# Sliding-window attention: all four head groups transpose their probabilities by DMA, with a reworked interleaving against the projections

A Trainium2 kernel in Tile, reviewed for correctness before it was run.

## The reference

~~~python
import jax, jax.numpy as jnp
from jax import lax
import numpy as np
D_MODEL = 2048
BATCH = 1
SEQ = 256
DEPTH = 2
RMS_EPS = 1e-5
HEAD_DIM = 64
SWA_Q_HEADS = (D_MODEL // 2) // HEAD_DIM
SWA_GQA_RATIO = 4
SWA_KV_HEADS = SWA_Q_HEADS // SWA_GQA_RATIO
SWA_GROUP = SWA_Q_HEADS // SWA_KV_HEADS
WINDOW = 128
BLOCK = 128
MLSTM_HEADS = 4
MLSTM_V_DIM = (D_MODEL // 2) // MLSTM_HEADS
MLSTM_QK_DIM = MLSTM_V_DIM // 2
MLSTM_CHUNK = 128
GATE_SOFTCAP = 15.0
FOX_HEAD_DIM = 128
FOX_HEADS = D_MODEL // FOX_HEAD_DIM
FOX_BLOCK = 128
FFN_HIDDEN = -(-(8 * D_MODEL) // (3 * 256)) * 256
EVEN_SIZES = (SWA_Q_HEADS * HEAD_DIM, SWA_KV_HEADS * HEAD_DIM, SWA_KV_HEADS * HEAD_DIM,
              MLSTM_HEADS * MLSTM_QK_DIM, MLSTM_HEADS * MLSTM_QK_DIM,
              MLSTM_HEADS * MLSTM_V_DIM, MLSTM_HEADS * MLSTM_V_DIM,
              MLSTM_HEADS, MLSTM_HEADS)
EVEN_IN = sum(EVEN_SIZES)
EVEN_MIX = SWA_Q_HEADS * HEAD_DIM + MLSTM_HEADS * MLSTM_V_DIM
FOX_SIZES = (FOX_HEADS * FOX_HEAD_DIM, FOX_HEADS * FOX_HEAD_DIM, FOX_HEADS * FOX_HEAD_DIM, FOX_HEADS)
FOX_IN = sum(FOX_SIZES)
FOX_MIX = FOX_HEADS * FOX_HEAD_DIM
kernel_name = "hybrid_swa_mlstm_fox_trunk"
def rms_norm(x, g):
    xf = x.astype(jnp.float32)
    y = xf * lax.rsqrt(jnp.mean(xf * xf, axis=-1, keepdims=True) + RMS_EPS)
    return (y * g.astype(jnp.float32)).astype(x.dtype)
def split_cols(t, sizes):
    out, start = [], 0
    for s in sizes:
        out.append(t[..., start:start + s])
        start += s
    return out
def softcap(t):
    return GATE_SOFTCAP * jnp.tanh(t / GATE_SOFTCAP)
def alibi_slopes(n):
    return 2.0 ** (-8.0 * jnp.arange(1, n + 1, dtype=jnp.float32) / n)
def sliding_window_attention(q, k, v, sinks):
    B, S = q.shape[0], q.shape[1]
    nb = S // BLOCK
    qb = q.reshape(B, nb, BLOCK, SWA_KV_HEADS, SWA_GROUP, HEAD_DIM)
    def band(t):
        tb = t.reshape(B, nb, BLOCK, SWA_KV_HEADS, HEAD_DIM)
        prev = jnp.concatenate([jnp.zeros_like(tb[:, :1]), tb[:, :-1]], axis=1)
        return jnp.concatenate([prev, tb], axis=2)
    kb, vb = band(k), band(v)
    qi = jnp.arange(BLOCK)[:, None] + BLOCK
    kj = jnp.arange(2 * BLOCK)[None, :]
    dist = qi - kj
    key_abs = (jnp.arange(nb)[:, None, None] - 1) * BLOCK + kj
    valid = (dist >= 0) & (dist < WINDOW) & (key_abs >= 0)
    slopes = alibi_slopes(SWA_Q_HEADS).reshape(SWA_KV_HEADS, SWA_GROUP, 1, 1)
    scores = jnp.einsum('bnqhgd,bnkhd->bnhgqk', qb, kb,
                        preferred_element_type=jnp.float32) * (HEAD_DIM ** -0.5)
    scores = scores - slopes * dist.astype(jnp.float32)
    scores = jnp.where(valid[:, None, None], scores, -jnp.inf)
    sink = sinks.astype(jnp.float32).reshape(SWA_KV_HEADS, SWA_GROUP, 1, 1)
    m = jnp.maximum(jnp.max(scores, axis=-1, keepdims=True), sink)
    p = jnp.exp(scores - m)
    probs = p / (jnp.sum(p, axis=-1, keepdims=True) + jnp.exp(sink - m))
    out = jnp.einsum('bnhgqk,bnkhd->bnqhgd', probs.astype(v.dtype), vb)
    return out.reshape(B, S, SWA_Q_HEADS * HEAD_DIM)
def mlstm_chunkwise(q, k, v, i_pre, f_pre):
    B, S = q.shape[0], q.shape[1]
    L = MLSTM_CHUNK
    nc = S // L
    H = MLSTM_HEADS
    f32 = jnp.float32
    def chunks(t):
        return jnp.transpose(t.reshape(B, nc, L, H, -1), (0, 3, 1, 2, 4)).astype(f32)
    def gchunks(t):
        return jnp.transpose(t.reshape(B, nc, L, H), (0, 3, 1, 2))
    qc = chunks(q) * (MLSTM_QK_DIM ** -0.5)
    kc, vc = chunks(k), chunks(v)
    log_i = gchunks(i_pre)
    log_f = jax.nn.log_sigmoid(gchunks(f_pre))
    b = jnp.cumsum(log_f, axis=-1)
    b_last = b[..., -1]
    a = b_last[..., None] - b + log_i
    a_max = jnp.max(a, axis=-1)
    w = jnp.exp(a - a_max[..., None])
    dC = jnp.einsum('bhcl,bhcld,bhcle->bhcde', w, kc, vc)
    dn = jnp.einsum('bhcl,bhcld->bhcd', w, kc)
    def step(carry, xs):
        C, n, m = carry
        dC_c, dn_c, bl, am = xs
        m_new = jnp.maximum(bl + m, am)
        decay = jnp.exp(bl + m - m_new)
        scale = jnp.exp(am - m_new)
        C_new = decay[..., None, None] * C + scale[..., None, None] * dC_c
        n_new = decay[..., None] * n + scale[..., None] * dn_c
        return (C_new, n_new, m_new), (C, n, m)
    init = (jnp.zeros((B, H, MLSTM_QK_DIM, MLSTM_V_DIM), f32),
            jnp.zeros((B, H, MLSTM_QK_DIM), f32),
            jnp.zeros((B, H), f32))
    xs = (jnp.moveaxis(dC, 2, 0), jnp.moveaxis(dn, 2, 0),
          jnp.moveaxis(b_last, 2, 0), jnp.moveaxis(a_max, 2, 0))
    _, (C_prev, n_prev, m_prev) = lax.scan(step, init, xs)
    C_prev = jnp.moveaxis(C_prev, 0, 2)
    n_prev = jnp.moveaxis(n_prev, 0, 2)
    m_prev = jnp.moveaxis(m_prev, 0, 2)
    causal = jnp.tril(jnp.ones((L, L), dtype=bool))
    log_D = b[..., :, None] - b[..., None, :] + log_i[..., None, :]
    log_D = jnp.where(causal, log_D, -jnp.inf)
    g = b + m_prev[..., None]
    m_t = jnp.maximum(g, jnp.max(log_D, axis=-1))
    D = jnp.exp(log_D - m_t[..., None])
    inter = jnp.exp(g - m_t)
    qk = jnp.einsum('bhctd,bhcsd->bhcts', qc, kc) * D
    num = jnp.einsum('bhcts,bhcse->bhcte', qk, vc) + \
        inter[..., None] * jnp.einsum('bhctd,bhcde->bhcte', qc, C_prev)
    den = jnp.sum(qk, axis=-1) + inter * jnp.einsum('bhctd,bhcd->bhct', qc, n_prev)
    h = num / jnp.maximum(jnp.abs(den), jnp.exp(-m_t))[..., None]
    return jnp.transpose(h, (0, 2, 3, 1, 4)).reshape(B, S, H, MLSTM_V_DIM)
def swa_mlstm_mixer(xn, w_in, w_out, sinks, b_i, b_f, head_gain):
    B, S = xn.shape[0], xn.shape[1]
    proj = xn @ w_in
    q_s, k_s, v_s, q_m, k_m, v_m, o_m, i_m, f_m = split_cols(proj, EVEN_SIZES)
    attn = sliding_window_attention(q_s.reshape(B, S, SWA_Q_HEADS, HEAD_DIM),
                                    k_s.reshape(B, S, SWA_KV_HEADS, HEAD_DIM),
                                    v_s.reshape(B, S, SWA_KV_HEADS, HEAD_DIM), sinks)
    i_pre = softcap(i_m.astype(jnp.float32) + b_i.astype(jnp.float32))
    f_pre = softcap(f_m.astype(jnp.float32) + b_f.astype(jnp.float32))
    h = mlstm_chunkwise(q_m.reshape(B, S, MLSTM_HEADS, MLSTM_QK_DIM),
                        k_m.reshape(B, S, MLSTM_HEADS, MLSTM_QK_DIM),
                        v_m.reshape(B, S, MLSTM_HEADS, MLSTM_V_DIM), i_pre, f_pre)
    h = rms_norm(h, head_gain.reshape(MLSTM_HEADS, MLSTM_V_DIM))
    o = jax.nn.sigmoid(o_m.astype(jnp.float32)).reshape(B, S, MLSTM_HEADS, MLSTM_V_DIM)
    mem = (o * h).astype(xn.dtype).reshape(B, S, MLSTM_HEADS * MLSTM_V_DIM)
    return jnp.concatenate([attn.astype(xn.dtype), mem], axis=-1) @ w_out
def forgetting_attention_mixer(xn, w_in, b_f, w_out):
    B, S = xn.shape[0], xn.shape[1]
    nb = S // FOX_BLOCK
    proj = xn @ w_in
    q, k, v, f = split_cols(proj, FOX_SIZES)
    to_heads = lambda t: jnp.transpose(t.reshape(B, S, FOX_HEADS, FOX_HEAD_DIM), (0, 2, 1, 3))
    q, k, v = to_heads(q), to_heads(k), to_heads(v)
    log_f = jax.nn.log_sigmoid(f.astype(jnp.float32) + b_f.astype(jnp.float32))
    c = jnp.transpose(jnp.cumsum(log_f, axis=1), (0, 2, 1))
    q_blocks = jnp.moveaxis(q.reshape(B, FOX_HEADS, nb, FOX_BLOCK, FOX_HEAD_DIM), 2, 0)
    c_blocks = jnp.moveaxis(c.reshape(B, FOX_HEADS, nb, FOX_BLOCK), 2, 0)
    pos_blocks = jnp.arange(S).reshape(nb, FOX_BLOCK)
    k_pos = jnp.arange(S)
    scale = FOX_HEAD_DIM ** -0.5
    def one_block(args):
        qb, cb, pb = args
        s = jnp.einsum('bhqd,bhkd->bhqk', qb, k, preferred_element_type=jnp.float32) * scale
        s = s + cb[..., None] - c[:, :, None, :]
        s = jnp.where(pb[:, None] >= k_pos[None, :], s, -jnp.inf)
        p = jax.nn.softmax(s, axis=-1)
        return jnp.einsum('bhqk,bhkd->bhqd', p.astype(v.dtype), v)
    out = lax.map(one_block, (q_blocks, c_blocks, pos_blocks))
    out = jnp.transpose(out, (1, 0, 3, 2, 4)).reshape(B, S, FOX_MIX)
    return out @ w_out
def swiglu(xn, w_gate, w_up, w_down):
    return (jax.nn.silu(xn @ w_gate) * (xn @ w_up)) @ w_down
def setup_inputs(seed: int = 0) -> dict:
    key = jax.random.key(seed)
    ks = jax.random.split(key, 18)
    f32 = jnp.float32
    n_even = (DEPTH + 1) // 2
    n_odd = DEPTH // 2
    nrm = lambda k, shape, s: s * jax.random.normal(k, shape, f32)
    return {
        'x': nrm(ks[0], (BATCH, SEQ, D_MODEL), 1.0),
        'norm_mix': 1.0 + nrm(ks[1], (DEPTH, D_MODEL), 0.02),
        'norm_ffn': 1.0 + nrm(ks[2], (DEPTH, D_MODEL), 0.02),
        'norm_final': 1.0 + nrm(ks[3], (D_MODEL,), 0.02),
        'w_in_even': nrm(ks[4], (n_even, D_MODEL, EVEN_IN), D_MODEL ** -0.5),
        'w_out_even': nrm(ks[5], (n_even, EVEN_MIX, D_MODEL), EVEN_MIX ** -0.5),
        'swa_sinks': nrm(ks[6], (n_even, SWA_Q_HEADS), 0.5),
        'mlstm_b_i': nrm(ks[7], (n_even, MLSTM_HEADS), 0.1),
        'mlstm_b_f': jax.random.uniform(ks[8], (n_even, MLSTM_HEADS), f32, 3.0, 6.0),
        'mlstm_head_gain': 1.0 + nrm(ks[9], (n_even, MLSTM_HEADS * MLSTM_V_DIM), 0.02),
        'w_in_odd': nrm(ks[10], (n_odd, D_MODEL, FOX_IN), D_MODEL ** -0.5),
        'fox_b_f': jax.random.uniform(ks[11], (n_odd, FOX_HEADS), f32, 1.0, 4.0),
        'w_out_odd': nrm(ks[12], (n_odd, FOX_MIX, D_MODEL), FOX_MIX ** -0.5),
        'w_gate': nrm(ks[13], (DEPTH, D_MODEL, FFN_HIDDEN), D_MODEL ** -0.5),
        'w_up': nrm(ks[14], (DEPTH, D_MODEL, FFN_HIDDEN), D_MODEL ** -0.5),
        'w_down': nrm(ks[15], (DEPTH, FFN_HIDDEN, D_MODEL), FFN_HIDDEN ** -0.5),
    }
def reference(x, norm_mix, norm_ffn, norm_final, w_in_even, w_out_even, swa_sinks,
              mlstm_b_i, mlstm_b_f, mlstm_head_gain, w_in_odd, fox_b_f, w_out_odd,
              w_gate, w_up, w_down):
    h = x
    for layer in range(DEPTH):
        j = layer // 2
        xn = rms_norm(h, norm_mix[layer])
        if layer % 2 == 0:
            mix = swa_mlstm_mixer(xn, w_in_even[j], w_out_even[j], swa_sinks[j],
                                  mlstm_b_i[j], mlstm_b_f[j], mlstm_head_gain[j])
        else:
            mix = forgetting_attention_mixer(xn, w_in_odd[j], fox_b_f[j], w_out_odd[j])
        h = h + mix.astype(h.dtype)
        h = h + swiglu(rms_norm(h, norm_ffn[layer]), w_gate[layer], w_up[layer], w_down[layer])
    return rms_norm(h, norm_final)
_drawn_inputs = setup_inputs
def setup_inputs(seed=0):
    import zlib
    import numpy as np
    out = dict(_drawn_inputs(seed))
    spreads = {}
    factors = {'norm_ffn': 2.854,
     'norm_final': 8.649,
     'swa_sinks': 2.866,
     'mlstm_b_i': 64.0,
     'mlstm_head_gain': 6.388}
    for name, (base, spread) in spreads.items():
        noise = np.random.default_rng([zlib.crc32(name.encode()), seed]).standard_normal(out[name].shape)
        drawn = base * np.exp(spread * noise) if base else spread * noise
        out[name] = __import__('jax').numpy.asarray(drawn.astype(out[name].dtype))
    for name, factor in factors.items():
        out[name] = (out[name] * factor).astype(out[name].dtype)
    return out
~~~

## The kernel before

This version passed the check below.

Parts that the change does not touch are left out, as marked.

~~~python
from contextlib import ExitStack
import concourse.bass as bass
import concourse.tile as tile
from concourse import mybir
from concourse._compat import with_exitstack
F32 = mybir.dt.float32
BF16 = mybir.dt.bfloat16
F32R = mybir.dt.float32r
U16 = mybir.dt.uint16
AF = mybir.ActivationFunctionType
ALU = mybir.AluOpType
AX = mybir.AxisListType.X
PSUM = bass.MemoryType.PSUM
DRAM = bass.MemoryType.DRAM
P = 128
D = 2048
S = 256
NT = S // P
KT = D // P
FF = 5632
NB = 512
CK = 2
EPS = 1e-5
NEG = -1.0e30
SWA_H, HD, KVH = 16, 64, 4
ML_H, QK, VD = 4, 128, 256
FOX_H, FD = 16, 128
OFF_QS, OFF_KS = 0, 1024
OFF_QM, OFF_KM, OFF_VM, OFF_OM = 1536, 2048, 2560, 3584
CAP = 15.0
FILL = 16
WARM = 12
ORDER = ((0, 0), (0, 1), (1, 2), (0, 3), (1, 4), (0, 5), (1, 6), (0, 7))
DOWN = {
# ... lines 35 to 37 left out
DOWN_END = ((0, 0), (0, 1), (1, 2), (0, 3), (0, 5), (1, 4), (0, 6), (0, 7))
QK_ORDER = ((0, 0), (0, 1), (1, 2), (0, 4), (1, 3), (0, 5), (1, 6), (0, 7))
V_AT = 8
TURN_QK = (0, 1, 2, 3)
SCORES_AT = -1
HEAD_STEPS = ((0, 1), (0, 2), (0, 1, 3), (2, 1), (0, 3), (1, 2), (2, 3))
TURN_AT = (1, 2, 3, 5)
TURN_DOWN = (2, 3, 4, 6)
MID = 6
MID_DOWN = (4, 5, 5)
RAWS = 4
PARTS = (0, 3, 7, 11)
PASS = ((0, 1, 2, 3), (4, 5, 6), (7, 8, 9, 10))
DOWN_TURNED = ((0, 0), (0, 1), (1, 2), (0, 3), (1, 6), (0, 7), (1, 4), (0, 5))
# ... lines 52 to 74 left out
):
    nc = tc.nc
    sp_ = ctx.enter_context(tc.tile_pool(name="split", bufs=1))
    xh = sp_.tile([P, KT, S], F32R, name="xh")
    xl = sp_.tile([P, KT, S], F32R, name="xl")
    mh = sp_.tile([P, KT, S], F32R, name="mh")
    ml = sp_.tile([P, KT, S], F32R, name="ml")
    wp = ctx.enter_context(tc.tile_pool(name="wp", bufs=6))
    wr = ctx.enter_context(tc.tile_pool(name="wr", bufs=4))
    cp = ctx.enter_context(tc.tile_pool(name="cp", bufs=1))
    sm = ctx.enter_context(tc.tile_pool(name="sm", bufs=2))
    fill = ctx.enter_context(tc.tile_pool(name="fill", bufs=1)).tile([P, FILL], F32, name="fill")
    nc.gpsimd.memset(fill[:, 0:8], 0.0)
    pa = ctx.enter_context(tc.tile_pool(name="pa", bufs=4, space=PSUM))
    pm = ctx.enter_context(tc.tile_pool(name="pm", bufs=4, space=PSUM))
    dp = ctx.enter_context(tc.tile_pool(name="dp", bufs=1, space=DRAM))
    warm = cp.tile([P, 1], F32, name="warm")
# ... lines 92 to 94 left out
    gp = early.enter_context(tc.tile_pool(name="gp", bufs=1))
    xc = gp.tile([P, KT, S], F32, name="xc")
    gT = cp.tile([P, 4 * KT], F32, name="gT")
# ... lines 98 to 101 left out
    def load_raw(w, k0, c0, n, pool=wr, bufs=4):
        raw = pool.tile([P, CK, NB], F32, tag="raw", name="raw", bufs=bufs)
# ... lines 104 to 108 left out
    h = cp.tile([P, NT, D], F32, name="h")
# ... lines 110 to 112 left out
    def load_first(k0):
        raw = wr.tile([P, CK, NB], F32, tag="raw", name="raw", bufs=4)
# ... lines 115 to 125 left out
    ones = cp.tile([P, P], F32, name="ones")
    nc.gpsimd.memset(ones, 1.0)
    pw = pm.tile([P, 4, P], F32, tag="pm", name="pw")
    for i in range(WARM):
        nc.tensor.matmul(pw[:, i % 4, :], ones, ones, start=True, stop=True)
    ident = cp.tile([P, P], F32, name="ident")
# ... lines 132 to 135 left out
    upper = cp.tile([P, P], F32, name="upper")
# ... lines 137 to 139 left out
    mhalf = cp.tile([P, 8], F32, name="mhalf")
    nc.gpsimd.memset(mhalf, -0.5)
    bias_g = cp.tile([P, 8], F32, name="bias_g")
    sink = cp.tile([P, SWA_H], F32, name="sink")
    bias_f = cp.tile([P, FOX_H], F32, name="bias_f")
# ... lines 145 to 160 left out
    def split_chunk(raw, n, parts=1):
        hi = wp.tile([P, CK, NB], F32R, tag="hi", name="hi")
        lo = wp.tile([P, CK, NB], F32R, tag="lo", name="lo")
# ... lines 164 to 176 left out
    def new_acc():
        return [pa.tile([P, NB], F32, tag="acc", name="acc") for _ in range(NT)]
    def run_due(todo, step):
        while todo and todo[0][0] <= step:
            with tc.issue_after(latest[0].ins):
                todo.pop(0)[1]()
    def gemm(acc, lhs, w, c0, n, k_from, k_to, k_all, skew=1, halves=None):
        k0 = k_from
        while k0 < k_to:
# ... lines 186 to 190 left out
            order = [(i, t, acc[t], 0, n, 0) for i, t in order]
            if last and halves:
                head = [it for it in order if it[1] < NT - 1]
                end = [it[0] for it in order if it[1] == NT - 1]
# ... lines 195 to 197 left out
            for i, t, bank_, c0_, c1_, begins in order:
# ... lines 199 to 202 left out
                o = bank_[:, 0 : c1_ - c0_]
                ends = k == k_all - 1 or bool(halves and t == NT - 1 and not last and k == k_all - skew * CK - 1)
                nc.tensor.matmul(o, ah[:, ts], hi, start=(k == begins), stop=False)
                nc.tensor.matmul(o, ah[:, ts], lo, start=False, stop=False)
                last_mm[0] = nc.tensor.matmul(o, al[:, ts], hi, start=False, stop=ends)
            k0 += len(chunks) * CK
    def x_of(k):
        return xh[:, k, :], xl[:, k, :]
    def m_of(k):
        return mh[:, k, :], ml[:, k, :]
    def project(w, c0, n):
        acc = new_acc()
        gemm(acc, x_of, w, c0, n, 0, KT, KT)
        return acc
    sums = {}
    def square_sum(key, n):
        if n == 0:
            sums[key] = sm.tile([P, NT, 4], F32, tag="ss", name="ss")
        for t in range(NT):
            junk = sm.tile([P, NB], BF16, tag="junk", name="junk", bufs=1)
# ... lines 223 to 225 left out
    def rstd(key):
        tot = sm.tile([P, NT], F32, tag="tot", name="tot")
        nc.vector.reduce_sum(tot, sums[key], axis=AX)
        nc.vector.tensor_scalar(tot, tot, 1.0 / D, EPS, op0=ALU.mult, op1=ALU.add)
        r = sm.tile([P, NT], F32, tag="r", name="r")
        last_pow[0] = nc.gpsimd.tensor_tensor(out=r, in0=tot, in1=mhalf[:, 0:NT], op=ALU.pow)
        return r
    def sums_of(room, sh, sl, copies, full=None):
        if full is None:
            full = room.tmp([P, 2, NT, P], "full")
            copies(full.rearrange("p i t q -> p i (t q)"))
# ... lines 237 to 248 left out
    def join_planes(cb, turned):
        for b in range(2):
            one = turned[b] if len(turned) == 2 else turned[0][:, 8 * b : 8 * b + 8, :]
            nc.scalar.copy(
                cb[:, :, b].rearrange("p (k t q) -> p k t q", k=4, t=NT), one.rearrange("p (t k) q -> p k t q", t=NT)
            )
    def turn_scaled(room, idx, n, extra=None):
        hu = h[:, :, n * NB : (n + 1) * NB].bitcast(U16).rearrange("p t (n b) -> p t n b", b=2)
        flat, turned, ct = room.turn_tiles(n % 2)
        for b in range(2):
            nc.scalar.copy(flat[:, b, :].rearrange("p (t n) -> p t n", t=NT), hu[:, :, :, b])
        def start():
            with tc.issue_after(load[0].ins):
                turn_planes(turned, flat)
        def join():
# ... lines 264 to 273 left out
            for half in range(2):
                pair = 2 * n + half
                if extra is None or pair not in mixed_of(ORDER):
                    continue
                m = mixed_of(ORDER).index(pair)
# ... lines 279 to 284 left out
    def split_plain(dst_h, dst_l, src):
        last_split[0] = nc.scalar.copy(dst_h, src)
        nc.vector.tensor_tensor(out=dst_l, in0=src, in1=dst_h.bitcast(F32), op=ALU.subtract)
    def add_out(acc, n):
# ... lines 289 to 291 left out
    def transpose_many(dst, srcs, ps=(pm, "pm")):
        m = len(srcs)
        pt = ps[0].tile([P, 4, P], F32, tag=ps[1], name="ptm")
# ... lines 295 to 297 left out
    def attention(sp, q_of, k_of, v_of, dv, scale, bias0, bias1, k_tile, sinks=None, negc=None, s=None, ps=((pm, "pm"), (pm, "pm")), flats=None):
        if s is None:
            whole = sp.tile([P, 4, 3 * P], F32, tag="s", name="s", bufs=2)
            s = [whole[:, a:4:2, :] for a in range(2)]
        for half in range(2):
            hs = slice(half, 4, 2)
            p0 = ps[half][0].tile([P, 2, P], F32, tag=ps[half][1], name="p0")
# ... lines 305 to 310 left out
            p1 = ps[half][0].tile([P, 2, S], F32, tag=ps[half][1], name="p1")
# ... lines 312 to 318 left out
        mx = sm.tile([P, NT, 4], F32, tag="mx", name="mx")
# ... lines 320 to 322 left out
        neg = sm.tile([P, NT, 4], F32, tag="neg", name="neg")
        den = sm.tile([P, NT, 4], F32, tag="den", name="den")
        if sinks is not None:
            sk = sinks[:, None, :].broadcast_to([P, NT, 4])
            nc.vector.tensor_tensor(out=mx, in0=mx, in1=sk, op=ALU.max)
            nc.vector.tensor_scalar(neg, mx, -1.0, None, op0=ALU.mult)
# ... lines 329 to 339 left out
        if sinks is not None:
            es = sm.tile([P, NT, 4], F32, tag="es", name="es")
            nc.vector.tensor_tensor(out=es, in0=neg, in1=sk, op=ALU.add)
            nc.scalar.activation(es, es, AF.Exp)
            nc.vector.tensor_tensor(out=den, in0=den, in1=es, op=ALU.add)
        rec = sm.tile([P, NT, 4], F32, tag="rec", name="rec")
        nc.vector.reciprocal(rec, den)
        for b in range(NT):
            for j in range(4):
                e = s[j % 2][:, j // 2, parts[b]]
                last_mul[0] = nc.vector.tensor_scalar(e, e, rec[:, b, j : j + 1], None, op0=ALU.mult)
        if sinks is None:
            t01 = sp.tile([P, 6, S], F32, tag="t01", name="t01", bufs=1)
        if flats:
            n = 6 * P
            fu = [f[:, 0:n].bitcast(U16) for f in flats]
            at = t01.rearrange("p g s -> p (g s)") if sinks is None else whole.rearrange("p j n -> p (j n)")
            tu = at.bitcast(U16).rearrange("p (h i q) -> p h i q", h=2, q=P)
            for half in range(2):
                su = s[half].bitcast(U16).rearrange("p j (n b) -> p j n b", b=2)
                for b in range(2):
                    to = fu[half][:, b * n : (b + 1) * n].rearrange("p (j n) -> p j n", j=2)
                    if sinks is None:
                        nc.scalar.copy(to, su[:, :, :, b])
                    else:
                        nc.scalar.copy(to, su[:, :, :, b])
            yield
            with tc.issue_after(load[0].ins):
                for half in range(2):
                    nc.sync.dma_start_transpose(tu[:, half, :, :], fu[half])
            yield
            for half in range(2):
                cb = fu[half].rearrange("p (n b) -> p n b", b=2)
                for b in range(2):
                    nc.scalar.copy(cb[:, :, b].rearrange("p (i q) -> p i q", q=P), tu[:, half, 6 * b : 6 * b + 6, :])
            joined = [f[:, 0:n].rearrange("p (j n) -> p j n", j=2) for f in flats]
            yield
            per = P // dv
            pool, tag = (pa, "acc") if sinks is None else (pm, "pm")
            for q in range(0, 4 // per, 2):
                po = pool.tile([P, 2, S], F32, tag=tag, name="po")
                for i in range(2):
                    for u in range(per):
                        j = (q + i) * per + u
                        o, e = po[u * dv : (u + 1) * dv, i, :], joined[j % 2][:, j // 2, :]
                        nc.tensor.matmul(o, v_of(j, 0), e[:, 0:S], start=True, stop=False)
                        nc.tensor.matmul(o[:, P:S], v_of(j, 1), e[:, S : 3 * P], start=False, stop=True)
                ks = slice(k_tile + q, k_tile + q + 2)
                split_plain(mh[:, ks, :], ml[:, ks, :], po)
            return
        yield
        if sinks is None:
            t0, t1 = t01[:, 0:4, :], t01[:, 4:6, :].rearrange("p a (j q) -> p (a j) q", q=P)
        else:
            t0 = sp.tile([P, 4, S], F32, tag="t0", name="t0", bufs=1)
            t1 = sp.tile([P, 4, P], F32, tag="t1", name="t1", bufs=1)
        for half in range(2):
            pt = pm.tile([P, 2, S], F32, tag="pm", name="pp")
            for jj in range(2):
                j = 2 * half + jj
                for b in range(NT):
                    nc.tensor.transpose(pt[:, jj, b * P : (b + 1) * P], s[j % 2][:, j // 2, b * P : (b + 1) * P], ident)
            nc.scalar.copy(t0[:, 2 * half : 2 * half + 2, :], pt)
        pt = pm.tile([P, 4, P], F32, tag="pm", name="pp1")
        for j in range(4):
            nc.tensor.transpose(pt[:, j, :], s[j % 2][:, j // 2, 2 * P : 3 * P], ident)
        nc.vector.tensor_copy(t1, pt)
        def pv(po, j):
            nc.tensor.matmul(po, v_of(j, 0), t0[:, j, :], start=True, stop=False)
            nc.tensor.matmul(po[:, P : 2 * P], v_of(j, 1), t1[:, j, :], start=False, stop=True)
        yield
        per = P // dv
        for q in range(0, 4 // per, 2):
            po = pm.tile([P, 2, S], F32, tag="pm", name="po")
            for i in range(2):
                for u in range(per):
                    pv(po[u * dv : (u + 1) * dv, i, :], (q + i) * per + u)
            ks = slice(k_tile + q, k_tile + q + 2)
            split_plain(mh[:, ks, :], ml[:, ks, :], po)
    def run_next(pending):
# ... lines 420 to 422 left out
    def out_proj(w, idx, key, extra, room, begun=None, lead=0):
        last = KT - 4
        pending = []
        if lead:
            second = [new_acc() for _ in range(2)]
            gemm(second[0], m_of, w, 2 * NB, NB, 0, lead, KT)
        for n0 in (0, 2):
            if n0 == 0 and begun:
                accs = begun
            else:
                accs = second if lead else [new_acc() for _ in range(2)]
            for i in range(2):
                if n0:
                    for k0 in range(0, last, 4):
                        if i or k0 >= lead:
                            gemm(accs[i], m_of, w, (n0 + i) * NB, NB, k0, k0 + 4, KT)
                        if (k0 or lead) if i else k0 >= lead:
                            run_next(pending)
                gemm(accs[i], m_of, w, (n0 + i) * NB, NB, last, KT, KT)
                add_out(accs[i], n0 + i)
                pending += turn_scaled(room, idx, n0 + i, extra)
# ... lines 444 to 451 left out
    def bank(par, name):
        return pm.tile([P, NB], F32, tag="pm", name=name) if par else pa.tile([P, NB], F32, tag="acc", name=name)
    class Room:
        def __init__(self, pool, raws=RAWS, two=None):
            self.pool, self.raws, self.two_ = pool, raws, two
        def raw(self, m, w, k0, c0):
            if self.two_ and m == 0:
                return load_raw(w, k0, c0, NB)
            return load_raw(w, k0, c0, NB, self.pool, self.raws)
        def t4(self):
            return self.pool.tile([P, 2, NB], F32, tag="t4", name="t4", bufs=1)
        def two(self):
            if self.two_:
                self.two_.append(self.two_.pop(0))
                if self.two_[-1] is None:
                    return [wp.tile([P, CK, NB], F32R, tag=tag, name=tag) for tag in ("hi", "lo")]
                return self.two_[-1]
            return [self.pool.tile([P, 2, NB], F32R, tag=tag, name=tag, bufs=2) for tag in ("ht", "lt")]
        def c(self):
            return self.pool.tile([P, 4, NB], F32, tag="c", name="c", bufs=1)
        def tmp(self, shape, name):
            return self.pool.tile(shape, F32, tag="tmp", name=name, bufs=2)
        def turn_tiles(self, odd):
            if odd:
                a, b, ct = (self.pool.tile([P, 2 * NB], F32, tag="raw", name="turn", bufs=self.raws) for _ in range(3))
# ... lines 477 to 481 left out
            turned = [self.pool.tile([P, 8, P], U16, tag="tmp", name="turned", bufs=2) for _ in range(2)]
            return flat, turned, c[:, 0:2, :].rearrange("p a n -> p (a n)")
    class Inside(Room):
        def __init__(self, pool, raws, two, at):
            super().__init__(pool, raws, two)
            self.at, self.turn = at, 0
        def t4(self):
            return self.at[:, 1, 0 : 2 * NB].rearrange("p (a n) -> p a n", a=2)
        def c(self):
            return self.at[:, 0, :].rearrange("p (a n) -> p a n", a=4)
        def tmp(self, shape, name):
            self.turn = 1 - self.turn
            v = self.at[:, 1, (2 + self.turn) * NB : (3 + self.turn) * NB]
            if len(shape) == 2:
                return v
# ... lines 497 to 507 left out
    def pair_group(room, par, lhs, sums, mats, order, todo=(), row=lambda k: k, late=None):
# ... lines 509 to 511 left out
        kinds = [kind for kind, _ in order]
        t0, t1 = slice(0, P), slice(P, 2 * P)
        for pos, (kind, pair) in enumerate(order):
            k0 = 2 * pair
            if not kind:
                last = pos == len(order) - 1
                walk = [(i, t) for i in range(CK) for t in range(NT)]
                if last:
                    walk.sort(key=lambda it: it[1])
                for m, (w, c0) in enumerate(mats):
                    hi, lo = load_chunk(w, row(k0), c0, NB)
                    run_due(todo, pos)
                    for i, t in walk:
                        ah, al = lhs(k0 + i)
                        ts = slice(t * P, (t + 1) * P)
                        three(
                            plain[m][t], ah[:, ts], al[:, ts], hi[:, i, :], lo[:, i, :],
                            pos == 0 and i == 0, last and i == CK - 1,
                        )
                continue
            first, last = 1 not in kinds[:pos], 1 not in kinds[pos + 1 :]
            if first:
                prods = [bank(1 - par, "prod") for _ in range(4)]
            ra, rb = (room.raw(m, w, row(k0), c0) for m, (w, c0) in enumerate(mats))
            with ExitStack() as held:
                if first and late:
                    held.enter_context(tc.issue_after(late.ins))
                hg, lg = split_chunk(ra, NB)
# ... lines 540 to 543 left out
                hu = wp.tile([P, CK, NB], F32R, tag="hi", name="hi")
                lu = wp.tile([P, CK, NB], F32R, tag="lo", name="lo")
# ... lines 546 to 548 left out
            ht, lt = [], []
            for two in (t4, rb):
                hs, ls = room.two()
                split_plain(hs, ls, two)
                ht += [hs[:, 0, :], hs[:, 1, :]]
                lt += [ls[:, 0, :], ls[:, 1, :]]
# ... lines 555 to 572 left out
    def ffn(layer, fp, room, pending, sx, sd, key, idx_next=None, key_next=None, finish=None, then=None):
# ... lines 574 to 579 left out
        for part, (g0, g1) in enumerate(zip(PARTS, PARTS[1:])):
# ... lines 581 to 583 left out
            for g in PASS[part]:
# ... lines 585 to 600 left out
                turned = [fp.tile([P, 8, P], U16, tag="tmp", name="turned") for _ in range(2)]
# ... lines 602 to 626 left out
            def close(acc, n):
                if not end:
                    add_out(acc, n)
                elif idx_next is None:
                    finish(acc, n, gf)
                else:
# ... lines 633 to 638 left out
            for n0 in (0, 2):
                if end and idx_next is None and n0 == 2:
                    for n in (2, 3):
                        acc = new_acc()
                        halves = [pm.tile([P, NB // 2], F32, tag="pm", name="half") for _ in range(2)] if n == 3 else None
                        gemm(acc, m_of, wd, n * NB, NB, 0, nk, nk, skew=3 if n == 3 else 1, halves=halves)
                        if halves:
                            finish(acc, n, gf, halves)
# ... lines 647 to 649 left out
                plain, c = pair_group(
# ... lines 651 to 654 left out
                    [(wd, n0 * NB), (wd, (n0 + 1) * NB)],
                    DOWN_END if end and n0 == 2 else order,
                    todo + list(zip(TURN_DOWN, pending[0::2] + pending[1::2])),
                    row=lambda k, nk=nk, by=4 * (part == 1): (k + by) % nk,
# ... lines 659 to 662 left out
                if end and idx_next is None:
                    gf = [fp.tile([P, CK, NB], F32, tag="raw", name="gf", bufs=RAWS) for _ in range(2)]
# ... lines 665 to 677 left out
    def close_layer(layer, w_out, idx, key, begun=None, **rest):
        with tc.tile_pool(name=f"fp{layer}", bufs=2) as fp:
            nd = max(len(mixed_of(o)) for o in DOWN.values())
            sd = [fp.tile([P, nd, 4, P], F32R, name=f"sd{i}", bufs=1) for i in range(2)]
# ... lines 682 to 686 left out
    def fold(plain, c, scales):
        for m in range(2):
            for t in range(NT):
                o, f = c[:, 2 * m + t, :], scales[m][:, t : t + 1]
                nc.scalar.mul(o, o, f)
                nc.vector.scalar_tensor_tensor(out=o, in0=plain[m][t], scalar=f, in1=o, op0=ALU.mult, op1=ALU.add)
    acc0 = new_acc()
    for k0, k1 in ((0, 2), (2, 4), (4, 6), (6, 8), (8, 12), (12, 16)):
        with ExitStack() as order:
# ... lines 696 to 699 left out
        for k in range(k0, k1):
# ... lines 701 to 703 left out
            )
        gemm(acc0, x_of, wi, OFF_KS, NB, k0, k1, KT)
        if k0 == 8:
            with tc.issue_after(load[0].ins):
                nc.sync.dma_start(xc[:, 12:16, :], xt[:, 12:16, :])
    early.close()
    acc1 = new_acc()
    for n in range(4):
        gemm(acc1, x_of, wi, OFF_QS, NB, 4 * n, 4 * n + 4, KT)
        if n == 3:
            with tc.issue_after(load[0].ins):
# ... lines 715 to 719 left out
    with tc.tile_pool(name="ev", bufs=1) as ev:
        dist = ev.tile([P, S], F32, name="dist")
# ... lines 722 to 728 left out
        gain = ev.tile([P, ML_H * VD], F32, name="gain")
        with tc.issue_after(last_pow[0].ins):
            nc.gpsimd.dma_start(gain, mlstm_head_gain[0].partition_broadcast(P))
        def natural(sp, acc, n, name, scale=r):
            t_ = sp.tile([P, NT, n], F32, tag=name, name=name)
# ... lines 734 to 736 left out
        og = ev.tile([P, NT, ML_H * VD], F32, name="og")
# ... lines 738 to 742 left out
        with tc.tile_pool(name="sw", bufs=1) as sw:
            nk = KVH * HD
            kd = sw.tile([P, NT, KVH, 2, HD], F32, name="kd")
            vs = sw.tile([P, NT, nk], F32, name="vs")
# ... lines 747 to 753 left out
            ks = sw.tile([P, KVH, S], F32, name="ks")
            def turned(dst, src):
                whole = dst.rearrange("p g s -> p (g s)").bitcast(U16)
                flat = whole.rearrange("p (b n) -> p b n", b=2)
                su = src.bitcast(U16)
                for b in range(2):
                    nc.scalar.copy(flat[:, b, :], su.rearrange("p (n b) -> p n b", b=2)[:, :, b])
                room_ = su.rearrange("p (b i q) -> p b i q", b=2, q=P)
                with tc.issue_after(load[0].ins):
                    turn_planes([room_[:, b, :, :] for b in range(2)], flat)
                cb = whole.rearrange("p (n b) -> p n b", b=2)
                for b in range(2):
                    nc.scalar.copy(
                        cb[:, :, b].rearrange("p (g t q) -> p g t q", g=4, t=NT),
                        room_[:, b, :, :].rearrange("p (t g) q -> p g t q", t=NT),
                    )
                return dst
            turned(ks, kd.rearrange("p t g a d -> p (t g a d)"))
            def queries(qn):
                return turned(sw.tile([P, 4, S], F32, tag="qt", name="qt", bufs=1), qn.rearrange("p t n -> p (t n)"))
            def flats_of(g):
                if g not in (1,):
                    return None
                at = (h[:, 0, 0 : 2 * NB], h[:, 0, 2 * NB : 4 * NB]) if g % 2 else (h[:, 1, 0 : 2 * NB], h[:, 1, 2 * NB : 4 * NB])
                return at
            def swa(g, qall):
                qt = qall[:, (g % 2) * 2 : (g % 2) * 2 + 2, :]
                bias = sw.tile([P, 4, S], F32, tag="alibi", name="bias", bufs=2)
                for j in range(4):
                    slope = 2.0 ** (-8.0 * (4 * g + j + 1) / SWA_H)
                    nc.gpsimd.tensor_scalar(bias[:, j, :], dist, -slope, 1.0, op0=ALU.mult, op1=ALU.mult)
                def half_of(j):
                    return slice((j % 2) * HD, (j % 2 + 1) * HD)
                yield from attention(
                    sw,
                    lambda j, b: qt[half_of(j), j // 2, b * P : (b + 1) * P],
# ... lines 790 to 795 left out
                    2 * g,
                    sinks=sink[:, 4 * g : 4 * g + 4],
                    flats=flats_of(g),
                )
            qn = natural(sw, acc1, NB, "qn")
            qall = queries(qn)
            zero, one = swa(0, qall), swa(1, qall)
            next(zero)
            next(one)
            qacc = new_acc()
            gemm(qacc, x_of, wi, OFF_QS + NB, NB, 0, 8, KT)
            gemm(qacc, x_of, wi, OFF_QS + NB, NB, 8, 12, KT)
            next(one)
            gemm(qacc, x_of, wi, OFF_QS + NB, NB, 12, KT, KT)
            next(zero)
            next(zero, None)
            qn = natural(sw, qacc, NB, "qn")
            qall = queries(qn)
            tacc, oacc = new_acc(), new_acc()
            c_t, c_o = OFF_OM + 768, OFF_OM + NB
            gemm(tacc, x_of, wi, c_t, 264, 0, 4, KT)
            next(one)
            next(one, None)
            two, three_ = swa(2, qall), swa(3, qall)
            next(two)
            next(three_)
            gemm(tacc, x_of, wi, c_t, 264, 4, KT, KT)
            gemm(oacc, x_of, wi, c_o, 256, 0, 4, KT)
            next(two)
            gemm(oacc, x_of, wi, c_o, 256, 4, 8, KT)
            next(two, None)
            gemm(oacc, x_of, wi, c_o, 256, 8, KT, KT)
            acc = tacc
            gates = ev.tile([P, NT, 8], F32, name="gates")
            for t in range(NT):
                nc.vector.scalar_tensor_tensor(
                    out=gates[:, t, :], in0=acc[t][:, 256:264], scalar=r[:, t : t + 1], in1=bias_g, op0=ALU.mult, op1=ALU.add
                )
            gate_out(acc, 768, 256)
            nc.scalar.activation(gates, gates, AF.Tanh, scale=1.0 / CAP)
            nc.vector.tensor_scalar(gates, gates, CAP, None, op0=ALU.mult)
            ig = gates[:, :, 0:4]
            nlf = ev.tile([P, NT, 4], F32, name="nlf")
            with tc.issue_after(last_exp[0].ins):
                nc.scalar.activation(nlf, gates[:, :, 4:8], AF.Exp, scale=-1.0)
            ln_ = nc.scalar.activation(nlf, nlf, AF.Ln, bias=1.0)
            with tc.issue_after(ln_.ins):
                gate_out(oacc, NB, 256)
            oacc = new_acc()
            gemm(oacc, x_of, wi, OFF_OM, NB, 0, 4, KT)
            next(three_)
            gemm(oacc, x_of, wi, OFF_OM, NB, 4, 6, KT)
            next(three_, None)
            pu = pm.tile([P, NB], F32, tag="pm", name="pu")
            for c in range(NT):
                uo = pu[0:4, c * P : (c + 1) * P]
                nc.tensor.matmul(uo, ig[:, c, :], ident, start=True, stop=False)
                nc.tensor.matmul(uo, nlf[:, c, :], upper, start=False, stop=True)
            nc.tensor.matmul(pu[0:4, 2 * P : 2 * P + 1], nlf[:, 0, :], ones[:, 0:1], start=True, stop=True)
            ut = ev.tile([4, 2 * P + 1], F32, name="ut")
            nc.vector.tensor_copy(ut, pu[0:4, 0 : 2 * P + 1])
            mt = ev.tile([4, S], F32, name="mt")
            edge = ev.tile([4, 42], F32, name="edge")[:, 0:2]
# ... lines 859 to 865 left out
            )
            gemm(oacc, x_of, wi, OFF_OM, NB, 6, 10, KT)
        pn = pm.tile([P, NB], F32, tag="pm", name="pn")
        for c in range(NT):
# ... lines 870 to 874 left out
        nat = ev.tile([P, 3, NT, 4], F32, name="nat")
        nc.vector.tensor_copy(nat.rearrange("p a c h -> p (a c h)"), pn[:, 0:24])
        un = ev.tile([P, NT, 4], F32, name="un")
        nc.vector.tensor_tensor(out=un, in0=ig, in1=nat[:, 0, :, :], op=ALU.add)
        ex = ev.tile([P, 4, 4], F32, name="ex")
# ... lines 880 to 882 left out
        nc.scalar.activation(ex, ex, AF.Exp)
        gemm(oacc, x_of, wi, OFF_OM, NB, 10, 14, KT)
        scratch_m = dp.tile([ML_H, S], F32, name="scratch_m")
        nc.gpsimd.dma_start(scratch_m, mt)
        with tc.tile_pool(name="mp", bufs=1) as mp:
            s0 = [mp.tile([P, len(mixed_of(QK_ORDER)), 4, P], F32R, name=f"s0{i}") for i in range(2)]
            dt_ = mp.tile([P, ML_H, NT, P], F32, name="dt_")
            qmt, kmt = (mp.tile([P, ML_H, S], F32, name=nm) for nm in ("qmt", "kmt"))
            ce = mp.tile([P, ML_H, VD + 1], F32, name="ce")
            ve = mp.tile([P, NT, ML_H, VD + 1], F32, name="ve")
# ... lines 893 to 904 left out
            for j, pair in enumerate(mixed_of(QK_ORDER)):
                sums_from(room, s0[0][:, j, :, :], s0[1][:, j, :, :], x_of, pair)
            def sums_m(pair):
                j = mixed_of(QK_ORDER).index(pair)
                return s0[0][:, j, :, :], s0[1][:, j, :, :]
            gemm(oacc, x_of, wi, OFF_OM, NB, 14, KT, KT)
            gate_out(oacc, 0, NB)
            rq = sm.tile([P, NT], F32, tag="rq", name="rq")
            nc.vector.tensor_scalar(rq, r, QK**-0.5, None, op0=ALU.mult)
            plain, c = pair_group(room, 1, x_of, sums_m, [(wi, OFF_QM), (wi, OFF_KM)], QK_ORDER)
            fold(plain, c, (rq, r))
            qm, km = c[:, 0:2, :], c[:, 2:4, :]
# ... lines 917 to 920 left out
            ):
                whole = dst.rearrange("p g s -> p (g s)").bitcast(U16)
                flat = whole.rearrange("p (b n) -> p b n", b=2)
                turned = room_[:, 0 : 2 * NB].bitcast(U16).rearrange("p (b i q) -> p b i q", b=2, q=P)
                for b in range(2):
                    nc.scalar.copy(flat[:, b, :].rearrange("p (t n) -> p t n", t=NT), cu[:, 2 * m : 2 * m + 2, :, b])
                def start(flat=flat, turned=turned):
                    with tc.issue_after(load[0].ins):
                        turn_planes([turned[:, b, :, :] for b in range(2)], flat)
                def join(whole=whole, turned=turned):
                    cb = whole.rearrange("p (n b) -> p n b", b=2)
                    for b in range(2):
                        nc.scalar.copy(
                            cb[:, :, b].rearrange("p (g t q) -> p g t q", g=4, t=NT),
                            turned[:, b, :, :].rearrange("p (t g) q -> p g t q", t=NT),
# ... lines 936 to 938 left out
            qsc = mp.tile([P, ML_H, QK], F32, name="qsc")
            kw = mp.tile([P, ML_H, QK], F32, name="kw")
# ... lines 941 to 944 left out
            qst = mp.tile([P, ML_H, P], F32, name="qst")
            def mlstm(hh):
                pc = bank(0, "pc")
                nc.tensor.matmul(pc[:, 0 : VD + 1], kw[:, hh, :], ve[:, 0, hh, :], start=True, stop=True)
                nc.vector.tensor_copy(ce[:, hh, :], pc[:, 0 : VD + 1])
                yield
                hv = mp.tile([P, NT, VD], F32, tag="hv", name="hv", bufs=2)
                st = sm.tile([P, 4, NT], F32, tag="st", name="st")
                for c in range(NT):
# ... lines 954 to 964 left out
                    junk = sm.tile([P, NB], BF16, tag="junk", name="junk", bufs=1)
# ... lines 966 to 987 left out
                for b in range(2):
                    nc.scalar.copy(fu[:, b, :], hu[:, :, b])
                yield
                with tc.issue_after(load[0].ins):
                    turn_planes([tu[:, b, :, :] for b in range(2)], fu)
                yield
                cb = flat.bitcast(U16).rearrange("p (n b) -> p n b", b=2)
                for b in range(2):
                    nc.scalar.copy(
                        cb[:, :, b].rearrange("p (i t q) -> p i t q", i=2, t=NT),
                        tu[:, b, :, :].rearrange("p (t i) q -> p i t q", t=NT),
                    )
                split_plain(mh[:, k : k + 2, :], ml[:, k : k + 2, :], flat.rearrange("p (i s) -> p i s", i=2))
            plain, c = pair_group(
                room, 0, x_of, sums_m, [(wi, OFF_VM), (wi, OFF_VM + NB)], QK_ORDER, list(zip(TURN_QK, starts + joins))
            )
            nc.gpsimd.memset(ve[:, :, :, VD : VD + 1], 1.0)
# ... lines 1005 to 1027 left out
            for c in range(NT):
                pq = pa.tile([P, ML_H, P], F32, tag="acc", name="pq")
# ... lines 1030 to 1041 left out
    late = ctx.enter_context(tc.tile_pool(name="late", bufs=1))
    sx = [late.tile([P, len(mixed_of(ORDER)), 4, P], F32R, name=f"sx{i}") for i in range(2)]
    wi1 = w_in_odd[0]
    VT = 2 * FD
# ... lines 1046 to 1048 left out
    FIRST_ODD = [(0, 0, NB, k) for k in range(0, 8, 2)] + [(1, 14 * FD, VT + FOX_H, k) for k in range(0, 8, 2)]
# ... lines 1050 to 1061 left out
    with tc.tile_pool(name="od", bufs=1) as od:
        def nat1(acc, n, name, bufs=1):
            t_ = od.tile([P, NT, n], F32, tag=name, name=name, bufs=bufs)
# ... lines 1065 to 1071 left out
        fg = od.tile([P, NT, FOX_H], F32, name="fg")
# ... lines 1073 to 1082 left out
        nl = od.tile([P, NT, FOX_H], F32, name="nl")
# ... lines 1084 to 1096 left out
        pc = pm.tile([P, NB], F32, tag="pm", name="pcf")
# ... lines 1098 to 1100 left out
        negc = od.tile([P, NT, FOX_H], F32, name="negc")
        nc.vector.tensor_copy(negc.rearrange("p t h -> p (t h)"), pc[:, 0 : 2 * FOX_H])
        pr = pm.tile([P, NB], F32, tag="pm", name="prf")
# ... lines 1104 to 1106 left out
        negct = od.tile([FOX_H, S], F32, name="negct")
        nc.vector.tensor_copy(negct, pr[0:FOX_H, 0:S])
        scratch = dp.tile([FOX_H, S], F32, name="scratch")
        nc.gpsimd.dma_start(scratch, negct)
        last_join = [None]
        def turn_heads(c, places):
            cu = c.bitcast(U16).rearrange("p a (n b) -> p a n b", b=2)
            heads, starts, joins = [], [], []
            for m, turned in enumerate(places):
                a = od.tile([P, 4, S], F32, tag=("qt", "kt")[m], name="heads", bufs=2)
# ... lines 1117 to 1137 left out
        def small_places():
            return [od.tile([P, 8, P], U16, tag="tmp", name="turned", bufs=2) for _ in range(2)]
        def attend(i, heads, s, ps, flats=None):
            qt, kt = heads
            cb1 = od.tile([P, 4, S], F32, tag="cb1", name="cb1", bufs=1)
            nc.gpsimd.dma_start(cb1, scratch[4 * i : 4 * i + 4, :].partition_broadcast(P))
            cb0 = od.tile([P, 4, P], F32, tag="cb0", name="cb0", bufs=1)
# ... lines 1145 to 1172 left out
        for i in range(4):
# ... lines 1174 to 1178 left out
            if i == 0:
                t0 = od.tile([P, 6, S], F32, tag="t01", name="turn0", bufs=1)[:, 0:4, :]
# ... lines 1181 to 1185 left out
            spare = [
                od.tile([P, CK, NB], F32, tag="raw", name="s", bufs=2)
# ... lines 1188 to 1238 left out
    fs = cp.tile([P, NT, 5], F32, name="fs")
    ft = cp.tile([P, 3, NT], F32, name="ft")
    def finish(acc, n, gf, halves=None):
        gn_ = gf[n // CK][:, n % CK, :]
        for t in range(NT):
# ... lines 1244 to 1248 left out
            for a in range(pieces):
# ... lines 1250 to 1252 left out
                junk = sm.tile([P, NB], BF16, tag="junk", name="junk", bufs=1)
# ... lines 1254 to 1276 left out
_INS = [
# ... lines 1278 to 1294 left out
_OUTS = [((1, S, D), "float32")]
def kernel(**inputs):
# ... lines 1297 to 1307 left out
    for name in _INS:
        a = _np.ascontiguousarray(inputs[name])
        arrays[f"in_{name}_dram"] = a
        args.append(
            nc.dram_tensor(f"in_{name}_dram", a.shape, _mybir.dt.from_np(a.dtype), kind="ExternalInput").ap()
        )
    for i, (shape, dtype) in enumerate(_OUTS):
        dt = _mybir.dt.from_np(_np.dtype(dtype))
        args.append(nc.dram_tensor(f"out_{i}_dram", shape, dt, kind="ExternalOutput").ap())
# ... lines 1317 to 1321 left out
~~~

## The change

The change moves the probability transposes of all four sliding-window groups off the tensor engine and onto the DMA transpose path that only group 1 used. Each group splits its fp32 probabilities into two uint16 planes in the idle `h` buffer, transposes the planes by DMA, joins them again and multiplies by V. Groups 0 and 1 transpose into a separate `t01` tile, so their score tiles free early for groups 2 and 3, and their plane copies run on VectorE. One more yield separates softmax from the plane copies, and the caller's `next` calls are spread between the projection gemms so that the transfers hide behind matmuls.

~~~diff
--- before.py
+++ after.py
@@ -347,23 +347,28 @@
         for b in range(NT):
             for j in range(4):
                 e = s[j % 2][:, j // 2, parts[b]]
                 last_mul[0] = nc.vector.tensor_scalar(e, e, rec[:, b, j : j + 1], None, op0=ALU.mult)
+        wide = sinks is None or k_tile < 4
         if sinks is None:
             t01 = sp.tile([P, 6, S], F32, tag="t01", name="t01", bufs=1)
         if flats:
             n = 6 * P
             fu = [f[:, 0:n].bitcast(U16) for f in flats]
-            at = t01.rearrange("p g s -> p (g s)") if sinks is None else whole.rearrange("p j n -> p (j n)")
+            if wide and sinks is not None:
+                t01 = sp.tile([P, 6, S], F32, tag="t01", name="t01", bufs=1)
+            at = (t01.rearrange("p g s -> p (g s)") if wide else whole.rearrange("p j n -> p (j n)"))
             tu = at.bitcast(U16).rearrange("p (h i q) -> p h i q", h=2, q=P)
+            if sinks is not None:
+                yield
             for half in range(2):
                 su = s[half].bitcast(U16).rearrange("p j (n b) -> p j n b", b=2)
                 for b in range(2):
                     to = fu[half][:, b * n : (b + 1) * n].rearrange("p (j n) -> p j n", j=2)
-                    if sinks is None:
+                    if sinks is None or k_tile >= 4:
                         nc.scalar.copy(to, su[:, :, :, b])
                     else:
-                        nc.scalar.copy(to, su[:, :, :, b])
+                        nc.vector.tensor_copy(to, su[:, :, :, b])
             yield
             with tc.issue_after(load[0].ins):
                 for half in range(2):
                     nc.sync.dma_start_transpose(tu[:, half, :, :], fu[half])
@@ -390,10 +395,10 @@
         yield
         if sinks is None:
             t0, t1 = t01[:, 0:4, :], t01[:, 4:6, :].rearrange("p a (j q) -> p (a j) q", q=P)
         else:
-            t0 = sp.tile([P, 4, S], F32, tag="t0", name="t0", bufs=1)
-            t1 = sp.tile([P, 4, P], F32, tag="t1", name="t1", bufs=1)
+            t01 = sp.tile([P, 6, S], F32, tag="t01", name="t01", bufs=1)
+            t0, t1 = t01[:, 0:4, :], t01[:, 4:6, :].rearrange("p a (j q) -> p (a j) q", q=P)
         for half in range(2):
             pt = pm.tile([P, 2, S], F32, tag="pm", name="pp")
             for jj in range(2):
                 j = 2 * half + jj
@@ -771,9 +776,9 @@
             turned(ks, kd.rearrange("p t g a d -> p (t g a d)"))
             def queries(qn):
                 return turned(sw.tile([P, 4, S], F32, tag="qt", name="qt", bufs=1), qn.rearrange("p t n -> p (t n)"))
             def flats_of(g):
-                if g not in (1,):
+                if g not in (0, 1, 2, 3):
                     return None
                 at = (h[:, 0, 0 : 2 * NB], h[:, 0, 2 * NB : 4 * NB]) if g % 2 else (h[:, 1, 0 : 2 * NB], h[:, 1, 2 * NB : 4 * NB])
                 return at
             def swa(g, qall):
@@ -801,31 +806,35 @@
             qall = queries(qn)
             zero, one = swa(0, qall), swa(1, qall)
             next(zero)
             next(one)
-            qacc = new_acc()
-            gemm(qacc, x_of, wi, OFF_QS + NB, NB, 0, 8, KT)
-            gemm(qacc, x_of, wi, OFF_QS + NB, NB, 8, 12, KT)
+            qacc = project(wi, OFF_QS + NB, NB)
+            next(zero)
             next(one)
-            gemm(qacc, x_of, wi, OFF_QS + NB, NB, 12, KT, KT)
-            next(zero)
-            next(zero, None)
             qn = natural(sw, qacc, NB, "qn")
             qall = queries(qn)
             tacc, oacc = new_acc(), new_acc()
             c_t, c_o = OFF_OM + 768, OFF_OM + NB
+            two, three_ = swa(2, qall), swa(3, qall)
             gemm(tacc, x_of, wi, c_t, 264, 0, 4, KT)
+            next(zero)
+            gemm(tacc, x_of, wi, c_t, 264, 4, 8, KT)
             next(one)
-            next(one, None)
-            two, three_ = swa(2, qall), swa(3, qall)
             next(two)
             next(three_)
-            gemm(tacc, x_of, wi, c_t, 264, 4, KT, KT)
+            next(zero)
+            gemm(tacc, x_of, wi, c_t, 264, 8, KT, KT)
+            next(zero, None)
+            next(one)
             gemm(oacc, x_of, wi, c_o, 256, 0, 4, KT)
+            next(one, None)
             next(two)
+            next(three_)
             gemm(oacc, x_of, wi, c_o, 256, 4, 8, KT)
+            next(two)
+            gemm(oacc, x_of, wi, c_o, 256, 8, KT, KT)
+            next(two)
             next(two, None)
-            gemm(oacc, x_of, wi, c_o, 256, 8, KT, KT)
             acc = tacc
             gates = ev.tile([P, NT, 8], F32, name="gates")
             for t in range(NT):
                 nc.vector.scalar_tensor_tensor(
@@ -841,8 +850,9 @@
             ln_ = nc.scalar.activation(nlf, nlf, AF.Ln, bias=1.0)
             with tc.issue_after(ln_.ins):
                 gate_out(oacc, NB, 256)
             oacc = new_acc()
+            next(three_)
             gemm(oacc, x_of, wi, OFF_OM, NB, 0, 4, KT)
             next(three_)
             gemm(oacc, x_of, wi, OFF_OM, NB, 4, 6, KT)
             next(three_, None)
~~~

## The check

The check is the build for the chip, then a run in the instruction-level simulator with its race detector on. The run must end, and the outputs must be finite and agree with the reference within bounds. The ways it can end:

A. it passes
B. a data race: two accesses to the same memory (SBUF, PSUM or DRAM) that nothing orders, a PSUM bank conflict among them
C. a semaphore race: a wait that different increments can meet, or an increment or clear that is not ordered with a wait and can change what the wait sees
D. deadlock or hang: instructions wait on each other for ever, whether the build finds the cycle, the simulator stops, or the run times out
E. NaN or inf turns up in an output or on the way
F. wrong values: finite, but they differ from the reference by more than the check allows
G. a read of memory that was never written or still holds another tile's data, or an access out of bounds
H. the build refuses the kernel: no space, an operand or instruction that the hardware rules do not allow, or a check of the builder such as low-precision accumulation
I. the chip stops the program with an error

## The review, before the run

**Generator steps.** With sinks and flats there are now four yields: before the plane copies, after them, after the transposes, and after the join. Each group therefore needs five calls.
- `zero`: the opening call, one after `project`, one after tacc 0–4, one after `next(three_)`, then `next(zero, None)`. That is five.
- `one`, `two` and `three_` also count to five, each ending in `next(..., None)`.

No group loses its PV matmul or its `split_plain` into `mh`/`ml`. The fox path gets no extra yield, because that yield sits under `if sinks is not None`.

**`t01`, bufs=1 (least trusted place).** The code writes group 1's transposes (its third call) before group 0's join (its fourth call) reads group 0's `t01`. Group 1's first write must therefore wait for ScalarE copies that come later in the program.
- Those joins need only group 0's transposes and its own planes in `h`.
- Between the two points stand the first steps of `two` and `three_`. They need the second `qall`, whose transposes were issued earlier, and `s` slots.
- Nothing there reads group 1's `t01`. The edge from `issue_after(load[0].ins)` points only back to an earlier load.
- Even if later sync loads queued behind the blocked transposes, group 0's join would not need them. There is no cycle.

**`s`, bufs=2.** Groups 2 and 3 take the slots of groups 0 and 1. `wide` is true for `k_tile` 0 and 2, so there `at` is `t01`, and the last access to `whole` is the plane copy in the second call. Both second calls precede `next(two)`. Groups 2 and 3 transpose in place into `whole`, as group 1 did before. All plane copies precede the transposes in the trace, so the overwrite is tracked.

**Flats in `h`.** Groups 0 and 2 use `h[:, 1]`; groups 1 and 3 use `h[:, 0]`. Group 2's copies come after `next(zero, None)`, and group 3's come after `next(one, None)`. Each reuse follows the last PV read of `joined`.

Whether `h[:, 1]` is free here rests on lines not shown. The old kernel already used `h[:, 0]` as scratch. The `Inside` room's `at` is indexed as a [P, 2, 2048] scratch, which fits `h` and suggests the residual arrives later.

**Shapes.**
- Each flat is 768 fp32, or 1536 uint16. Two plane writes of 768 fill it, so nothing unwritten is transposed.
- `t01` has 6·256 = 1536 fp32, equal to `whole` at 4·384. Both give `tu` as two halves of twelve 128-column blocks.
- The join reads blocks 6b to 6b+5 of each half, unchanged.

**Dtype.** Even if `nc.vector.tensor_copy` from uint16 to uint16 passes through fp32, the values stay below 2^16. The Trainium skill's VectorE page puts integer exactness below 2^24, so the bits survive. The DMA transpose then only moves data.

**Space.** `t0` (4 KiB) plus `t1` (2 KiB) per partition become `t01` (6 KiB). The SBUF budget does not grow.

**PSUM.**
- `po` comes from `pm` for sinks, as before. Its two column groups run one after the other, each with its own `start=True`.
- `pa` holds `tacc` and `oacc` after `natural` drains `qacc`. The last `oacc` waits for `gate_out` on `tacc`, as before.
- The k ranges of `tacc` (0–4, 4–8, 8–16) and `oacc` (0–4, 4–8, 8–16) are complete.

**Other tiles.**
- `qt` (bufs=1) is read by groups 0 and 1 in their first calls, before the second `queries`.
- The `sm` statistics and `alibi` bias are consumed in the first call.
- `last_exp` is group 3's, traced well before `nlf`; no back edge arises.
- All transposes issue from `nc.sync`, so there is one transpose stream.

Chances: A 0.85, B 0.02, C 0.01, D 0.05, E 0.01, F 0.03, G 0.01, H 0.02, I 0.00.
Forecast: A

## The result

The version passed the check. It also gave the right result on a Trainium2 chip.

## An earlier try

An earlier version of this change produced NaN or inf:

~~~text
NonfiniteError: h_98 has 55 nan elements, 0.1678466796875%
~~~

From that version to this one:

~~~diff
--- before.py
+++ after.py
@@ -352,18 +352,20 @@
         if sinks is None:
             t01 = sp.tile([P, 6, S], F32, tag="t01", name="t01", bufs=1)
         if flats:
             n = 6 * P
             fu = [f[:, 0:n].bitcast(U16) for f in flats]
             if wide and sinks is not None:
                 t01 = sp.tile([P, 6, S], F32, tag="t01", name="t01", bufs=1)
             at = (t01.rearrange("p g s -> p (g s)") if wide else whole.rearrange("p j n -> p (j n)"))
             tu = at.bitcast(U16).rearrange("p (h i q) -> p h i q", h=2, q=P)
+            if sinks is not None:
+                yield
             for half in range(2):
                 su = s[half].bitcast(U16).rearrange("p j (n b) -> p j n b", b=2)
                 for b in range(2):
                     to = fu[half][:, b * n : (b + 1) * n].rearrange("p (j n) -> p j n", j=2)
                     if sinks is None or k_tile >= 4:
                         nc.scalar.copy(to, su[:, :, :, b])
                     else:
                         nc.vector.tensor_copy(to, su[:, :, :, b])
             yield
@@ -800,39 +802,43 @@
                     sinks=sink[:, 4 * g : 4 * g + 4],
                     flats=flats_of(g),
                 )
             qn = natural(sw, acc1, NB, "qn")
             qall = queries(qn)
             zero, one = swa(0, qall), swa(1, qall)
             next(zero)
             next(one)
             qacc = project(wi, OFF_QS + NB, NB)
+            next(zero)
+            next(one)
             qn = natural(sw, qacc, NB, "qn")
             qall = queries(qn)
             tacc, oacc = new_acc(), new_acc()
             c_t, c_o = OFF_OM + 768, OFF_OM + NB
             two, three_ = swa(2, qall), swa(3, qall)
             gemm(tacc, x_of, wi, c_t, 264, 0, 4, KT)
             next(zero)
             gemm(tacc, x_of, wi, c_t, 264, 4, 8, KT)
-            next(zero)
             next(one)
             next(two)
             next(three_)
+            next(zero)
             gemm(tacc, x_of, wi, c_t, 264, 8, KT, KT)
             next(zero, None)
             next(one)
             gemm(oacc, x_of, wi, c_o, 256, 0, 4, KT)
             next(one, None)
             next(two)
+            next(three_)
             gemm(oacc, x_of, wi, c_o, 256, 4, 8, KT)
             next(two)
             gemm(oacc, x_of, wi, c_o, 256, 8, KT, KT)
+            next(two)
             next(two, None)
             acc = tacc
             gates = ev.tile([P, NT, 8], F32, name="gates")
             for t in range(NT):
                 nc.vector.scalar_tensor_tensor(
                     out=gates[:, t, :], in0=acc[t][:, 256:264], scalar=r[:, t : t + 1], in1=bias_g, op0=ALU.mult, op1=ALU.add
                 )
             gate_out(acc, 768, 256)
             nc.scalar.activation(gates, gates, AF.Tanh, scale=1.0 / CAP)
~~~

## Which parts matter

Each of these was run through the same check:

- the change without its part at lines 356 to 358 (from `at = t01.rearrange("p g s -> p (g s)") if sinks is None else whole.rea`) of the kernel before: was refused by the build ("StopIteration:  /   line 1324, in kernel: trunk(tc, *args) /   line 820, in trunk: next(zero)")
- the change without its part at lines 362 to 395 (from `if sinks is None:`) of the kernel before: passed the check

## Why

The riskiest places are the two halves of `h` that serve as plane buffers, the single `t01` slot, and the match between yields and `next` calls.

**`h`: order of the calls.** Groups 0 and 2 share `h[:, 1]`, and groups 1 and 3 share `h[:, 0]`. `h` is one tile, so no slot is released between groups. Tile keeps conflicting accesses to the same bytes in the order in which the code writes them, so the calls in the caller must already be right.

In this version group 0 copies its planes in its second call and reads `joined` for the last time in `next(zero, None)`. Group 2 overwrites the half in its second call, the `next(two)` that follows `next(one, None)`. Group 1 finishes at `next(one, None)`, and group 3 copies in the `next(three_)` after it. No group writes a half that another still needs.

The earlier try got this wrong. It had no yield before the plane copies, so a group's first call did softmax and copies together. Its `next(two)` and `next(three_)` stood before `next(zero, None)` and before the `next(one)` that joins.
- Group 2's uint16 planes replaced group 0's joined probabilities, and group 0's PV matmul then read pairs of plane words as fp32.
- Group 1's join then wrote over group 3's planes before they were transposed.

The message fits this. 55 elements at 0.1678466796875% makes 32768, which is 128 × 256, the size of the moving operand `e[:, 0:S]` in the PV matmul, and the tile named is `h_98`. As an estimate, take the low halves as random bits and about half the probabilities as masked to zero. One nonzero word in 256 then has an all-ones exponent, which gives about 64. The message does not name the instruction, so this attribution is a reading.

The fix changed only the yield and the calls. The yield lets groups 2 and 3 do softmax early and touch `h` later. Its accesses were ordered in both versions, but in the earlier one the order was wrong. That explains a NaN report and not a race.

**Yields against calls.** With flats and sinks there are four yields, so five calls per group, and each group gets five. The run without the part at lines 356 to 358 lost the new yield and stopped with StopIteration at `next(zero)`. With three yields, group 0's fourth call runs to the `return`, and that call has no default. That run removed the `wide` choice of `at` as well, but it says nothing about that choice because it stopped first.

**`t01`, bufs=1.** In code order group 1's transposes (its third call) stand before group 0's join (its fourth). Group 1's first write, the waiter, therefore waits for group 0's join, the holder, which stands later. The join needs only group 0's transposes and its own planes in `h`, and nothing between the two reads group 1's `t01`. The build and the run finished, so no cycle exists in this order.

**`s`, bufs=2.** With `wide` true for groups 0 and 1, their last access to `whole` is the plane copy in the second call, before the first `next(two)`. If they transposed into `whole`, groups 2 and 3 would wait for joins that stand later in the code. Whether that would still build was not run.

**Engine of the copies.** The run without lines 362 to 395 passed. It put the copies of groups 0 and 1 back on ScalarE, so VectorE is not needed for correctness. The `t0`/`t1` fallback also lies in that part. It is not reached with sinks, since `flats_of` now serves all four groups and that path returns first.

**Not settled.** Neither the need for `wide` nor the yield alone without the reordered calls was run.

## On a chip

The result reports a right answer on a Trainium2 chip, so for that run the question is closed. One hazard to ask about on a chip is overlap between transposing DMA streams: the Trainium skill's DMA page says two such streams in flight can silently corrupt both outputs. Tile serializes transposing DMAs on different streams. The DMA transposes in the code shown issue from `nc.sync`, while the body of `turn_planes` is left out.

## The review in hindsight

The forecast was right. The step that decided it was: "Group 2's copies come after `next(zero, None)`, and group 3's come after `next(one, None)`. Each reuse follows the last PV read of `joined`." That is the very condition the earlier try broke, and the review checked it by call order in the code. The count of five calls per group was the other step that mattered, and the StopIteration run shows what a mismatch does.

One weakness is of emphasis. The review named `t01` as the place to trust least and gave `h` a short paragraph. A wait on a pool slot is enforced by Tile, and a cycle shows at build. A wrong call order on slices of one long-lived tile need not be refused by the build and can end in bad data, as the earlier try shows. The check of `h` was right, but it deserved at least as much room as `t01`.

The concern whether `h[:, 1]` is free rested on lines left out and turned out harmless.

## What to carry to other kernels

When generators share slices of one long-lived tile as scratch, write out every `next` call with what it reads and writes, and check that each reuse stands after the last access of the previous user. Tile keeps the written order of conflicting accesses, so a wrong order can give NaN or wrong data rather than a race report; the earlier try gave NaN. When a yield is added or removed, recount the calls of every generator: the run without the yield ended in StopIteration at build.
